# A change to a kernel

A Trainium2 kernel in Tile. Each change is traced through the code before it is run; then its result is given, and at the end why.

## The inputs

From the reference program:

~~~python
D_MODEL = 1024
BATCH = 1
SEQ = 1024
DEPTH = 2
CTX_LEN = 256
GRID_W = 64
EPS = 1e-6
SSD_HEADS = 16
SSD_HEAD_DIM = 64
SSD_WIDTH = SSD_HEADS * SSD_HEAD_DIM
SSD_GROUPS = 2
SSD_STATE = 128
SSD_CONV = 5
SSD_CHUNK = 128
SSD_XBC = SSD_WIDTH + 2 * SSD_GROUPS * SSD_STATE
DT_MIN = 0.001
DT_MAX = 0.1
ATT_HEADS = 8
ATT_KV_HEADS = 2
ATT_HEAD_DIM = 64
ATT_WIDTH = ATT_HEADS * ATT_HEAD_DIM
ATT_KV_WIDTH = ATT_KV_HEADS * ATT_HEAD_DIM
WINDOW = 128
ATT_BLOCK = 128
ROPE_BASE = 10000.0
CONV_WIDTH = 512
CONV_KERNEL = 31
MIX_WIDTH = SSD_WIDTH + ATT_WIDTH + CONV_WIDTH
IN_SIZES = (SSD_XBC, SSD_WIDTH, 2 * SSD_HEADS, ATT_WIDTH, ATT_KV_WIDTH, ATT_KV_WIDTH, ATT_WIDTH, 2 * CONV_WIDTH, CONV_WIDTH)
IN_WIDTH = sum(IN_SIZES)
kernel_name = 'hybrid_ssd_swa_conformer_prefix_block'
_drawn_inputs = setup_inputs
def setup_inputs(seed: int = 0) -> dict:
    key = jax.random.key(seed)
    ks = jax.random.split(key, 24)
    f32 = jnp.float32
    def nrm(k, shape, s):
        return jax.random.normal(k, shape, f32) * s
    u = jax.random.uniform(ks[10], (DEPTH, 2, SSD_HEADS), f32)
    dt0 = jnp.exp(u * (math.log(DT_MAX) - math.log(DT_MIN)) + math.log(DT_MIN))
    return {
        'x': nrm(ks[0], (BATCH, SEQ, D_MODEL), 1.0),
        'c': nrm(ks[1], (BATCH, D_MODEL), 1.0),
        'ctx': nrm(ks[2], (BATCH, CTX_LEN, D_MODEL), 1.0),
        'c_ctx': nrm(ks[3], (D_MODEL,), 1.0),
        'w_mod': nrm(ks[4], (DEPTH, D_MODEL, 3 * D_MODEL), 0.5 * D_MODEL ** -0.5),
        'b_mod': nrm(ks[5], (DEPTH, 3 * D_MODEL), 0.02),
        'norm_w': 1.0 + nrm(ks[6], (DEPTH, D_MODEL), 0.02),
        'w_in': nrm(ks[7], (DEPTH, D_MODEL, IN_WIDTH), D_MODEL ** -0.5),
        'ssd_conv_w': nrm(ks[8], (DEPTH, SSD_CONV, SSD_XBC), SSD_CONV ** -0.5),
        'ssd_conv_b': nrm(ks[9], (DEPTH, SSD_XBC), 0.02),
        'ssd_dt_bias': dt0 + jnp.log(-jnp.expm1(-dt0)),
        'ssd_a_log': jnp.log(jax.random.uniform(ks[11], (DEPTH, 2, SSD_HEADS), f32, 1.0, 16.0)),
        'ssd_d': 1.0 + nrm(ks[12], (DEPTH, SSD_HEADS), 0.1),
        'ssd_norm_w': 1.0 + nrm(ks[13], (DEPTH, SSD_WIDTH), 0.02),
        'attn_sink': nrm(ks[14], (DEPTH, ATT_HEADS), 0.5),
        'conv_dw_w': nrm(ks[15], (DEPTH, CONV_KERNEL, CONV_WIDTH), CONV_KERNEL ** -0.5),
        'conv_dw_b': nrm(ks[16], (DEPTH, CONV_WIDTH), 0.02),
        'conv_ln_w': 1.0 + nrm(ks[17], (DEPTH, CONV_WIDTH), 0.02),
        'conv_ln_b': nrm(ks[18], (DEPTH, CONV_WIDTH), 0.02),
        'conv_pw_w': nrm(ks[19], (DEPTH, CONV_WIDTH, CONV_WIDTH), CONV_WIDTH ** -0.5),
        'conv_pw_b': nrm(ks[20], (DEPTH, CONV_WIDTH), 0.02),
        'w_out': nrm(ks[21], (DEPTH, MIX_WIDTH, D_MODEL), MIX_WIDTH ** -0.5),
        'final_norm_w': 1.0 + nrm(ks[22], (D_MODEL,), 0.02),
    }
def setup_inputs(seed=0):
    import zlib
    import numpy as np
    out = dict(_drawn_inputs(seed))
    spreads = {}
    factors = {'ctx': 4.62,
     'norm_w': 6.397,
     'ssd_conv_b': 6.573,
     'ssd_d': 5.122,
     'ssd_norm_w': 8.0,
     'attn_sink': 8.0,
     'conv_dw_b': 8.0,
     'conv_ln_w': 8.0,
     'conv_ln_b': 8.0,
     'conv_pw_b': 8.0,
     'final_norm_w': 2.815}
    for name, (base, spread) in spreads.items():
        noise = np.random.default_rng([zlib.crc32(name.encode()), seed]).standard_normal(out[name].shape)
        drawn = base * np.exp(spread * noise) if base else spread * noise
        out[name] = jnp.asarray(drawn.astype(out[name].dtype))
    for name, factor in factors.items():
        out[name] = (out[name] * factor).astype(out[name].dtype)
    return out
~~~

## The kernel

This version passes the check below. Parts that the changes do not touch are left out, as marked.

~~~python
from contextlib import ExitStack
import numpy as np
import concourse.bass as bass
import concourse.tile as tile
from concourse import mybir
from concourse.masks import make_identity
F32 = mybir.dt.float32
F32R = mybir.dt.float32r
BF16 = mybir.dt.bfloat16
I32 = mybir.dt.int32
AF = mybir.ActivationFunctionType
ALU = mybir.AluOpType
PSUM = bass.MemoryType.PSUM
DRAM = bass.MemoryType.DRAM
P = 128
DEPTH = 2
SEQ = 1024
CTX = 256
T = SEQ + CTX
NCH = T // P
D = 1024
KD = D // P
EPS = 1e-6
NEG = -3.0e38
C_X, C_B, C_C, C_Z, C_DT = 0, 1024, 1280, 1536, 2560
C_Q, C_K, C_V, C_AG = 2592, 3104, 3232, 3360
C_VAL, C_GT, C_CG = 3872, 4384, 4896
CTXB = (0, 256)
LATB = ((256, 512), (768, 512))
ALLB = (CTXB,) + LATB
R_BMOD, R_NW, R_CW, R_CB, R_SNW, R_DWB, R_LNW, R_LNB, R_PWB = 0, 24, 32, 92, 104, 112, 116, 120, 124
TCARGS = dict(schedule_with_timeline_sim=True)
RA = 1340
NW = 4
NR = 4
# ... lines 36 to 38 left out
def build(tc, A, out, stop=None, dbg=None):
# ... lines 40 to 42 left out
    def pool(name, bufs=1, space=None, stack=es, side=None):
# ... lines 44 to 52 left out
    hp = pool("hp", 8)
    wp = pool("wp", NW)
    dp = pool("dram", 1, DRAM)
    pj = pool("pj", 2, PSUM)
    def f32(ap):
        return ap.bitcast(F32)
    def f32r(ap):
        return ap.bitcast(F32R)
    def mm(o, l, r, start=True, stop=True):
        nc.tensor.matmul(o, l, r, start=start, stop=stop)
    def flat(ap):
        return ap.rearrange("p a b -> p (a b)")
    ident = cp.tile([P, P], F32, name="ident")
# ... lines 66 to 86 left out
    vec1, vec2, alog, dtb, dvec, sinkv, nsink = [], [], [], [], [], [], []
# ... lines 88 to 90 left out
    ystat = cp.tile([P, 2, NCH], F32, name="ystat")
    xTd = [dp.tile([P, KD, T], F32, name=f"xT{l}") for l in range(DEPTH)]
    oTd = [dp.tile([P, 16, T], F32, name=f"oT{l}") for l in range(DEPTH)]
# ... lines 94 to 105 left out
        for q, ps in zip(qs, ps_list):
# ... lines 107 to 119 left out
    def h_tiles(l):
        if l not in hcur:
            hcur[l] = ([hp.tile([P, T], F32R, tag="hA", name=f"hh{d}") for d in range(KD)],
                       [hp.tile([P, T], F32R, tag="hB", name=f"hl{d}") for d in range(KD)])
        return hcur[l]
    def norm_h(l, off, n, xs, r, np_, tag, **kw):
        hi, lo = h_tiles(l)
        ci = 1 if off < CTX else 0
        for d in range(KD):
            h = hi[d][:, off:off + n]
            t = np_.tile([P, 512], F32, tag=tag, name="hn", **kw)[:, 0:n]
            nc.vector.scalar_tensor_tensor(out=t, in0=xs[d], scalar=gmod[l][:, d, ci:ci + 1], in1=r, op0=ALU.mult, op1=ALU.mult)
            nc.scalar.activation(out=h, in_=t, func=AF.Identity, bias=shift(l, d, ci))
            nc.vector.scalar_tensor_tensor(out=lo[d][:, off:off + n], in0=t, scalar=shift(l, d, ci), in1=f32(h), op0=ALU.add, op1=ALU.subtract)
    def rsqrt(t, ms, count):
        y, x, a, b = (t[:, i, :] for i in range(4))
        nc.vector.tensor_scalar(out=x, in0=ms, scalar1=1.0 / count, scalar2=EPS, op0=ALU.mult, op1=ALU.add)
        nc.vector.tensor_scalar(out=y.bitcast(I32), in0=x.bitcast(I32), scalar1=-0.5, scalar2=1597463007.0, op0=ALU.mult, op1=ALU.add)
        for _ in range(4):
            nc.vector.scalar_tensor_tensor(out=a, in0=y, scalar=-0.5, in1=y, op0=ALU.mult, op1=ALU.mult)
            nc.vector.tensor_tensor(out=b, in0=a, in1=x, op=ALU.mult)
            nc.vector.scalar_tensor_tensor(out=y, in0=b, scalar=1.5, in1=y, op0=ALU.add, op1=ALU.mult)
        return y
    class SumSq:
        def __init__(self, np_, n, bufs=3):
            self.np_, self.n, self.acc, self.new, self.bufs = np_, n, None, None, bufs
        def add(self, ap):
            sq = self.np_.tile([P, 512], F32, tag="sq", name="sq", bufs=self.bufs)
            s = sq[:, 0:self.n]
            nc.scalar.activation(out=s, in_=ap, func=AF.Square)
            if self.acc is None:
                self.acc = s
                return
            if self.new is not None:
                nc.gpsimd.tensor_tensor(out=self.acc, in0=self.acc, in1=self.new, op=ALU.add)
            self.new = s
        def rsqrt(self, ps, count):
            nb = self.n // P
            nc.gpsimd.tensor_tensor(out=self.acc, in0=self.acc, in1=self.new, op=ALU.add)
            for i in range(nb):
# ... lines 160 to 167 stand in the diff
    with ExitStack() as st:
        ip = pool("init", 1, None, st)
# ... lines 170 to 173 left out
        nc.sync.dma_start(out=r3[0:8], in_=A["c"].rearrange("b (r p) -> (b r) p", p=P))
        nc.sync.dma_start(out=r3[8:16], in_=A["c_ctx"].rearrange("(r p) -> r p", p=P))
# ... lines 176 to 182 left out
        for part in (1, 0):
# ... lines 184 to 188 left out
        pt = tr()
# ... lines 190 to 197 left out
        def vectors(l):
# ... lines 199 to 213 left out
            pt = tr()
            nc.tensor.transpose(pt[:, 0:128], r1, ident)
            nc.tensor.transpose(pt[:, 128:252], r2, ident[0:124, 0:124])
            v1 = cp.tile([P, P], F32, name=f"vec1_{l}")
# ... lines 218 to 238 left out
        xraw = [hp.tile([P, T], F32, tag="hB", name=f"xr{d}") for d in range(KD)]
        hi, lo = h_tiles(0)
# ... lines 241 to 243 left out
        for off, n in ALLB:
# ... lines 245 to 249 left out
            rb = pj.tile([P, 512], F32, tag="pj", name="rb")
# ... lines 251 to 254 left out
            for d in range(KD):
                pt = tr()
                for i in range(n // P):
                    nc.tensor.transpose(pt[:, i * P:(i + 1) * P], xtok[off // P + i][:, d * P:(d + 1) * P], ident)
                per = D // n
# ... lines 260 to 266 left out
        for part in (1, 0):
# ... lines 268 to 276 left out
        for off, n in ALLB:
            ci = 1 if off < CTX else 0
            for d in range(KD):
                h, x = hi[d][:, off:off + n], xch[off, d]
                g = gmod[0][:, d, ci:ci + 1]
                nc.scalar.activation(out=h, in_=x, func=AF.Identity, scale=g, bias=shift(0, d, ci))
                if d % 2 or d == 6:
                    eng = nc.gpsimd if d % 2 else nc.vector
                    nc.vector.tensor_scalar(out=x, in0=x, scalar1=g, scalar2=shift(0, d, ci), op0=ALU.mult, op1=ALU.add)
                    eng.tensor_tensor(out=lo[d][:, off:off + n], in0=x, in1=f32(h), op=ALU.subtract)
                else:
# ... lines 288 to 293 stand in the diff
            hi = wp.tile([P, 4, P], F32R, tag="wh", name="wh")
# ... lines 295 to 301 stand in the diff
        units = []
        for u in range(2):
            def dmas(raw, u=u):
                o = 0
                for c0, w in cols:
                    nc.sync.dma_start(out=raw[:, :, o:o + w], in_=v[:, u * 4:u * 4 + 4, c0:c0 + w])
                    o += w
            units.append(split_unit(dmas, m))
        return units
    def load_wo(l, d):
        w = A["w_out"][l]
        c = slice(d * P, (d + 1) * P)
        v = w.rearrange("(k p) c -> p k c", p=P)
        units = []
        for u in range(4):
            def dmas(raw, u=u):
                if u == 2:
                    for g in range(2):
                        r0 = 1024 + g * 256
                        nc.sync.dma_start(out=raw[g * 64:(g + 1) * 64, :, :], in_=w[r0:r0 + 256, c].rearrange("(r p) c -> p r c", p=64))
                else:
                    nc.sync.dma_start(out=raw, in_=v[:, u * 4:u * 4 + 4, c])
            units.append(split_unit(dmas))
        return units
    def gemm1(units, rh, rl, n, m=P, order=None):
        ps = pj.tile([P, 512], F32, tag="pj", name="pj")
        o = ps[0:m, 0:n]
        ks = order or list(range(len(units) * 4))
        for k in ks:
            wh, wl = units[k // 4]
            h, w_ = rh(k), wh[:, k % 4, 0:m]
            mm(o, w_, h, start=(k == ks[0]), stop=False)
            mm(o, w_, rl(k), start=False, stop=False)
            mm(o, wl[:, k % 4, 0:m], h, start=False, stop=(k == ks[-1]))
        return o
    def gemm(l, units, blocks, use, m=P):
# ... lines 338 to 343 stand in the diff
        def tick(self):
            if not self.todo and self.prev is None:
                return
            ps = pj.tile([P, 512], F32, tag="pj", name="pm")
            if self.prev is not None:
                l, m, mr = self.prev
                self.prev = None
                mm(ps[:, 256:258], mr, sel2)
                nc.scalar.activation(out=modT[l][:, m, :], in_=ps[:, 256:258], func=AF.Identity, bias=vec1[l][:, R_BMOD + m:R_BMOD + m + 1])
                if m == 15:
                    scale_vec(l)
            if self.todo:
                l, m = self.todo.pop(0)
                us = []
                for u in range(2):
                    with tc.high_priority(WAHEAD):
                        t = wp.tile([P, 4, P], F32, tag="wr", name="wm", bufs=NR)
                        nc.sync.dma_start(out=t, in_=A["w_mod"][l].rearrange("(k p) c -> p k c", p=P)[:, u * 4:u * 4 + 4, m * P:(m + 1) * P])
                    us.append(t)
                for k in range(KD):
                    j = k % 4
                    mm(ps[32 * j:32 * j + 32, 0:P], sc32[:, k, :], us[k // 4][:, k % 4, :], start=(k < 4), stop=(k >= 4))
                mr = self.mp.tile([P, P], F32, tag="mr", name="mr", bufs=2)
                nc.scalar.activation(out=mr, in_=ps[:, 0:P], func=AF.Copy)
                self.prev = (l, m, mr)
    def ssd_section(l, last):
        v1 = vec1[l]
        gblocks = LATB if last else ALLB
        with ExitStack() as st:
            sp = pool(f"sd{l}", 1, None, st)
            pp = pool(f"sdp{l}", 1, PSUM, st)
# ... lines 375 to 387 stand in the diff
                nc.tensor.transpose(pdt[:, c * 32:(c + 1) * 32], dtr[0:32, c * P:(c + 1) * P], ident[0:32, 0:32])
            def d1(name, keep=False, dt_=F32):
# ... lines 390 to 441 left out
            for g in range(2):
# ... lines 443 to 445 left out
                for c0, t in ((0, cs), (48, ld)):
# ... lines 447 to 451 left out
                    nc.vector.tensor_tensor(out=q[2], in0=x, in1=q[1], op=ALU.subtract)
                nc.gpsimd.memset(qq[:, :, 96:P], -1.0)
                lt = sp.tile([P, T], BF16, tag=f"L{g}", name="L")
                for b0 in range(0, NCH, 4):
                    nb = min(4, NCH - b0)
                    pr = pp.tile([P, 1024], BF16, tag="sm", name="pr", bufs=3)
                    for c in range(b0, b0 + nb):
                        nc.tensor.transpose(pr[:, (c - b0) * P:(c - b0 + 1) * P], qq[:, c, :], identb)
                    nc.scalar.activation(out=lt[:, b0 * P:(b0 + nb) * P], in_=pr[:, 0:nb * P], func=AF.Copy)
# ... lines 461 to 488 stand in the diff
                gl = ra("gl")
                nc.gpsimd.memset(gl[:, 0:15], 0.0)
                nc.gpsimd.memset(gl[:, 271:301], 0.0)
                nc.gpsimd.memset(gl[:, 1325:1340], 0.0)
                hi, lo = hcur[l]
                for off, n in gblocks:
                    h, lw = (lambda k: hi[k][:, off:off + n]), (lambda k: lo[k][:, off:off + n])
                    sg = sp.tile([P, 512], F32, tag="sz", name="sg", bufs=3)
                    nc.scalar.activation(out=sg[:, 0:n], in_=gemm1(wg, h, lw, n), func=AF.Tanh, scale=0.5)
# ... lines 498 to 500 left out
                def taps():
                    for off, n in gblocks:
                        u0 = off if off < CTX else off + 30
                        u = sp.tile([P, 512], F32, tag="u", name="u", bufs=2)[:, 0:n]
                        nc.scalar.activation(out=u, in_=gl[:, u0:u0 + n], func=AF.Identity, scale=vec2[l][:, 0, j:j + 1], bias=v1[:, R_DWB + j:R_DWB + j + 1])
                        for t in range(1, 31):
                            g_, w_ = gl[:, u0 + t:u0 + t + n], vec2[l][:, t, j:j + 1]
                            nc.vector.scalar_tensor_tensor(out=u, in0=g_, scalar=w_, in1=u, op0=ALU.mult, op1=ALU.add)
                        nc.sync.dma_start(out=uTd[l][:, j, off:off + n], in_=u)
# ... lines 510 to 516 stand in the diff
                    ps = sm()
                    for c in range(b0, b0 + nb):
                        nc.tensor.transpose(ps[:, (c - b0) * P:(c - b0 + 1) * P], bt[:, c * P:(c + 1) * P], ident)
                    nc.scalar.activation(out=flat(btok[:, b0:b0 + nb, :]), in_=ps[:, 0:nb * P], func=AF.Copy)
                ct = conv5(C_C + g * P, 10 + g, sp.tile([P, T], F32, tag="ct", name="ct"))
# ... lines 522 to 529 left out
            def inputs(i):
                xk = [sp.tile([P, 2, 256], F32, tag="xk", name="xk", bufs=7) for _ in range(5)]
                for jj in range(2):
                    acc = conv5(C_X + (2 * i + jj) * P, 2 * i + jj)
# ... lines 534 to 541 left out
            def half(i, xk):
# ... lines 543 to 600 left out
                for si, (cf, cb) in enumerate(steps):
# ... lines 602 to 607 left out
                    if si < 9:
                        stp = sm()
                        for d, c in ((0, cf), (1, cb)):
                            xs = sp.tile([P, 256], F32, tag="xs", name="xs", bufs=2)
# ... lines 612 to 636 left out
            while mod.todo or mod.prev:
                mod.tick()
    def att_section(l, last):
        SW = [i ^ 16 for i in range(32)]
# ... lines 641 to 646 stand in the diff
            KH = [sa.tile([P, T], F32R, name=f"kh{g}") for g in range(2)]
            KL = [sa.tile([P, T], F32R, name=f"kl{g}") for g in range(2)]
            qt = sa.tile([P, 4, T], F32, name="qt")
            vtok = sa.tile([P, NCH, P], F32, name="vtok")
            with ExitStack() as st2:
# ... lines 652 to 654 left out
                nc.sync.dma_start(out=cos, in_=A["rope_cos"])
# ... lines 656 to 666 left out
                def use_k(off, n, ps):
                    kb = sb.tile([P, 512], F32, tag="kb", name="kb")
                    rope(kb[:, 0:n], off, n, ps)
                    cols = slice(off, off + n)
                    for g in range(2):
                        a, b = slice(g * 64, g * 64 + 64), slice(64 - g * 64, 128 - g * 64)
                        nc.scalar.activation(out=KH[g][a, cols], in_=kb[a, 0:n], func=AF.Copy)
                        nc.scalar.activation(out=KH[g][b, cols], in_=kb[a, 0:n], func=AF.Copy)
                        nc.vector.tensor_tensor(out=KL[g][a, cols], in0=kb[a, 0:n], in1=f32(KH[g][a, cols]), op=ALU.subtract)
                        nc.vector.tensor_tensor(out=KL[g][b, cols], in0=kb[a, 0:n], in1=f32(KH[g][a, cols]), op=ALU.subtract)
                gemm(l, load_w(l, ((C_K, P),)), ALLB, use_k)
# ... lines 678 to 684 stand in the diff
                gemm(l, load_w(l, ((C_V, P),)), ALLB, use_v)
                for r in range(4):
# ... lines 687 to 704 stand in the diff
                for g in range(2):
                    a, b = slice(g * 64, g * 64 + 64), slice(64 - g * 64, 128 - g * 64)
                    t = sp.tile([P, 4, P], F32R, tag="Q", name="Q", bufs=3)
                    nc.scalar.activation(out=t[a], in_=qt[a, :, nb_], func=AF.Copy)
                    nc.vector.tensor_tensor(out=t[b], in0=qt[a, :, nb_], in1=f32(t[a]), op=ALU.subtract)
                    Q.append(t)
# ... lines 711 to 713 left out
                sm_ = sums[:, 2, :]
                op = pp.tile([P, 512], F32, tag="o", name="o")
# ... lines 716 to 723 stand in the diff
                        for i in mpos:
                            mm(ss[:, i, :], identb, mask_lt if kb[i] < n else mask_gt, start=False, stop=True)
                        j = g * 4 + r
                        s = flat(ss[:, 0:nk, :])
                        nc.vector.tensor_reduce(out=ns[:, j:j + 1], in_=s, axis=mybir.AxisListType.X, op=ALU.max)
                        nc.vector.tensor_scalar(out=nm[:, j:j + 1], in0=ns[:, j:j + 1], scalar1=-0.125, scalar2=nsink[l][:, j:j + 1], op0=ALU.mult, op1=ALU.min)
                        p = sp.tile([P, 5, P], F32, tag="p", name="p", bufs=6)
# ... lines 731 to 737 stand in the diff
                        if i % 2:
                            nc.vector.tensor_copy(out=ptt, in_=pt)
                        else:
                            nc.scalar.activation(out=ptt, in_=pt, func=AF.Copy)
                        mm(op[g * 64:(g + 1) * 64, :], vtok[:, b, g * 64:(g + 1) * 64], ptt, start=(i == 0), stop=(i == nk - 1))
                nc.vector.tensor_tensor(out=ns, in0=sinkv[l], in1=nm, op=ALU.add)
# ... lines 744 to 750 stand in the diff
                        mm(rb[g * 64:(g + 1) * 64, r * P:(r + 1) * P], sm_[:, j:j + 1].to_broadcast([P, 64]), ident)
                rs = sp.tile([P, 512], F32, tag="ptt", name="rs", bufs=2)
                nc.scalar.activation(out=rs, in_=rb, func=AF.Copy)
                nc.vector.tensor_tensor(out=qt[:, :, nb_], in0=op.rearrange("p (a b) -> p a b", b=P), in1=rs.rearrange("p (a b) -> p a b", b=P), op=ALU.mult)
            def att_gate(off, n):
                for r in range(4):
                    w = load_w(l, ((C_AG + r * 64, 64), (C_AG + 256 + r * 64, 64)))
                    def use_g(off, n, ps, r=r):
                        sz = sp.tile([P, 512], F32, tag="sg", name="sz", bufs=SG)
                        nc.scalar.activation(out=sz[:, 0:n], in_=ps, func=AF.Tanh, scale=0.5)
                        nc.vector.scalar_tensor_tensor(out=sz[:, 0:n], in0=sz[:, 0:n], scalar=1.0, in1=ps, op0=ALU.add, op1=ALU.mult)
                        nc.gpsimd.tensor_tensor(out=sz[:, 0:n], in0=qt[:, r, off:off + n], in1=sz[:, 0:n], op=ALU.mult)
                        nc.sync.dma_start(out=oTd[l][:, 8 + r, off:off + n], in_=sz[:, 0:n])
                    gemm(l, w, ((off, n),), use_g)
            def z_gate(J):
                w = load_w(l, ((C_Z + J * P, P),))
                acc = sacc[0]
                if J % 4 == 0:
                    acc = sacc[0] = sp.tile([P, T], F32, tag="acc", name="acc")
                def use_z(off, n, ps):
                    sz = sp.tile([P, 512], F32, tag="sg", name="sz", bufs=SG)[:, 0:n]
                    y = sp.tile([P, 512], F32, tag="sg", name="y", bufs=SG)[:, 0:n]
                    nc.sync.dma_start(out=y, in_=yTd[l][:, J, off:off + n])
                    nc.scalar.activation(out=sz, in_=ps, func=AF.Tanh, scale=0.5)
                    nc.vector.scalar_tensor_tensor(out=sz, in0=sz, scalar=1.0, in1=ps, op0=ALU.add, op1=ALU.mult)
                    nc.gpsimd.tensor_tensor(out=y, in0=y, in1=sz, op=ALU.mult)
                    nc.sync.dma_start(out=oTd[l][:, J, off:off + n], in_=y)
                    ac = acc[:, off:off + n]
                    if J % 4 == 0:
                        nc.scalar.activation(out=ac, in_=y, func=AF.Square)
                    else:
                        nc.scalar.activation(out=sz, in_=y, func=AF.Square)
                        nc.gpsimd.tensor_tensor(out=ac, in0=ac, in1=sz, op=ALU.add)
# ... lines 784 to 796 stand in the diff
                nc.gpsimd.tensor_tensor(out=sm1, in0=us[:, 0, :], in1=us[:, 1, :], op=ALU.add)
                nc.gpsimd.tensor_tensor(out=sm1, in0=sm1, in1=us[:, 2, :], op=ALU.add)
                nc.gpsimd.tensor_tensor(out=sm1, in0=sm1, in1=us[:, 3, :], op=ALU.add)
                pm = pj.tile([P, 512], F32, tag="pj", name="pm")[:, 0:n]
                mm(pm, ones, sm1)
                for k in range(4):
                    nc.vector.scalar_tensor_tensor(out=us[:, k, :], in0=pm, scalar=-1.0 / 512, in1=us[:, k, :], op0=ALU.mult, op1=ALU.add)
# ... lines 804 to 887 stand in the diff
                xs = []
# ... lines 889 to 895 stand in the diff
                    ss.add(xb)
                    xs.append(xb)
                ps = pp.tile([P, 512], F32, tag="ms", name="ms")
# ... lines 899 to 908 stand in the diff
                            nc.tensor.transpose(pt[:, d * P:(d + 1) * P], xs[q * 4 + d][:, i * P:(i + 1) * P], ident)
                        c = slice(q * 512, q * 512 + 512)
                        if q:
                            nc.vector.scalar_tensor_tensor(out=ot[:, c], in0=pt, scalar=r[:, i:i + 1], in1=fnw[:, c], op0=ALU.mult, op1=ALU.mult)
                        else:
                            nc.scalar.activation(out=ot[:, c], in_=pt, func=AF.Copy, scale=r[:, i:i + 1])
# ... lines 915 to 943 stand in the diff
            for d in range(KD):
                nc.sync.dma_start(out=dbg["h"][d], in_=f32(hcur[l][0][d]))
        if stop == (l, "h"):
            break
# ... lines 948 to 957 stand in the diff
        lo_, hi_, c0 = dbg["orange"]
        nc.sync.dma_start(out=dbg["o"][:, lo_:hi_, c0:T], in_=oTd[dbg.get("layer", 0)][:, lo_:hi_, c0:T])
    es.close()
def rope_tables():
# ... lines 962 to 964 left out
    row, col = t // 64, t % 64
# ... lines 966 to 979 left out
def kernel(**inputs):
# ... lines 981 to 983 left out
    arrays, A = {}, {}
# ... lines 985 to 987 left out
    for n, a in feeds.items():
        arrays[n] = a
        A[n] = nc.dram_tensor(n, a.shape, mybir.dt.from_np(a.dtype), kind="ExternalInput").ap()
# ... lines 991 to 995 left out
~~~

## The check

Each version is built for the chip and then run in the instruction-level simulator with its race detector on. The run must end, and the outputs must be finite and agree with the reference within bounds. A version can fail by a data race, a semaphore race, a deadlock, NaN or inf, wrong values, a read of memory that it has not written, or a refusal by the build. The simulator fills memory that was never written with NaN and refuses most reads of bytes that still belong to an earlier tile. Tile gives a tile its slot at its first write; tiles of one tag take their slots in the order in which the code first writes them, while other ready work may be reordered; a deadlock over slots is found when the kernel is built.

## Change 1, to the kernel above

~~~diff
--- before.py
+++ after.py
@@ -160,8 +160,8 @@
                 mm(ps[:, i:i + 1], self.acc[:, i * P:(i + 1) * P], ones[:, 0:1])
             t = self.np_.tile([P, 4, 4], F32, tag="nt", name="nt", bufs=2)
             return rsqrt(t[:, :, 0:nb], ps[:, 0:nb], count)
-        def rows(self, ps, count):
-            r = self.rsqrt(ps, count)
+        def rows(self, ps, count, cols=None):
+            r = self.rsqrt(ps if cols is None else cols, count)
             for i in range(self.n // P):
                 mm(ps[:, i * P:(i + 1) * P], r[:, i:i + 1].to_broadcast([P, P]), ident)
             return ps[:, 0:self.n]
@@ -288,6 +288,7 @@
                     nc.vector.scalar_tensor_tensor(out=x, in0=x, scalar=g, in1=f32(h), op0=ALU.mult, op1=ALU.subtract)
                     nc.scalar.activation(out=lo[d][:, off:off + n], in_=x, func=AF.Identity, bias=shift(0, d, ci))
         vectors(1)
+    low_eng = [nc.gpsimd]
     def split_unit(dmas, m=P, w=4):
         with tc.high_priority(WAHEAD):
             raw = wp.tile([P, 4, P], F32, tag="wr", name="wr", bufs=NR)
@@ -295,7 +296,7 @@
             lo = wp.tile([P, 4, P], F32R, tag="wl", name="wl")
             dmas(raw)
             nc.scalar.activation(out=hi[:, :, 0:m], in_=raw[:, :, 0:m], func=AF.Copy)
-            nc.gpsimd.tensor_tensor(out=lo[:, :, 0:m], in0=raw[:, :, 0:m], in1=f32(hi[:, :, 0:m]), op=ALU.subtract)
+            low_eng[0].tensor_tensor(out=lo[:, :, 0:m], in0=raw[:, :, 0:m], in1=f32(hi[:, :, 0:m]), op=ALU.subtract)
         return hi, lo
     def load_w(l, cols, m=P):
         v = A["w_in"][l].rearrange("(k p) c -> p k c", p=P)
@@ -338,6 +339,30 @@
         hi, lo = hcur[l]
         for off, n in blocks:
             use(off, n, gemm1(units, lambda k: hi[k][:, off:off + n], lambda k: lo[k][:, off:off + n], n, m))
+    def stage(l, off, n, ops, ks, raw_tile, row_tile):
+        v1 = vec1[l]
+        rows = {}
+        for k in ks:
+            if k < 8 and k // 4 not in rows:
+                ps = row_tile()
+                for i in range(n // P):
+                    c = off // P + i
+                    mm(ps[:, i * P:(i + 1) * P], ystat[:, k // 4, c:c + 1].to_broadcast([P, P]), ident)
+                rows[k // 4] = ps[:, 0:n]
+            raw = raw_tile()[:, 0:n]
+            nc.gpsimd.dma_start(out=raw, in_=oTd[l][:, k, off:off + n])
+            f = 1.0 if k < 8 else 0.5
+            if k < 8:
+                nc.vector.scalar_tensor_tensor(out=raw, in0=raw, scalar=v1[:, R_SNW + k:R_SNW + k + 1], in1=rows[k // 4], op0=ALU.mult, op1=ALU.mult)
+            hi, lo = ops[k]
+            nc.scalar.activation(out=hi, in_=raw, func=AF.Copy, scale=f)
+            nc.vector.scalar_tensor_tensor(out=lo, in0=raw, scalar=f, in1=f32(hi), op0=ALU.mult, op1=ALU.subtract)
+    def hp_ops():
+        res = []
+        for k in range(16):
+            t = hp.tile([P, T], F32R, tag="hA" if k < 8 else "hB", name="hx")
+            res.append((t[:, 0:512], t[:, 512:1024]))
+        return res
     class Modulation:
         def __init__(self, todo, mp):
             self.todo, self.mp, self.prev = list(todo), mp, None
@@ -375,13 +400,42 @@
             def sm():
                 return pp.tile([P, 512], F32, tag="sm", name="sm", bufs=3)
             mod = Modulation([(0, m) for m in range(16, 24)] + [(1, m) for m in range(24)] if l == 0 else [], sp)
+            w = load_w(l, ((C_DT, 32),), m=32)
+            def use_dt(off, n, ps):
+                nc.scalar.activation(out=dtr[0:32, off:off + n], in_=ps, func=AF.Copy)
             def ra(name):
                 return sp.tile([P, RA], F32, tag="ra", name=name, bufs=NRA)
-            w = load_w(l, ((C_DT, 32),), m=32)
+            def conv5_parts(col, j, dst=None):
+                raw = ra("raw")
+                nc.gpsimd.memset(raw[:, 0:2], 0.0)
+                nc.gpsimd.memset(raw[:, 258:262], 0.0)
+                nc.gpsimd.memset(raw[:, 1286:1288], 0.0)
+                w = load_w(l, ((col, P),))
+                dst = raw if dst is None else dst
+                def use(off, n, ps):
+                    o = off + 2 if off < CTX else off + 6
+                    nc.scalar.activation(out=raw[:, o:o + n], in_=ps, func=AF.Copy)
+                    i0, o0, n = {0: (0, 0, 256), 256: (260, 256, 510), 768: (770, 766, 514)}[off]
+                    acc = sp.tile([P, 516], F32, tag="ac", name="acc", bufs=2)[:, 0:n]
+                    nc.scalar.activation(out=acc, in_=raw[:, i0:i0 + n], func=AF.Identity, scale=v1[:, R_CW + j:R_CW + j + 1], bias=v1[:, R_CB + j:R_CB + j + 1])
+                    for t in range(1, 5):
+                        cw = R_CW + 12 * t + j
+                        nc.vector.scalar_tensor_tensor(out=acc, in0=raw[:, i0 + t:i0 + t + n], scalar=v1[:, cw:cw + 1], in1=acc, op0=ALU.mult, op1=ALU.add)
+                    d = dst[:, o0:o0 + n]
+                    nc.scalar.activation(out=d, in_=acc, func=AF.Tanh)
+                    nc.vector.scalar_tensor_tensor(out=d, in0=d, scalar=1.0, in1=acc, op0=ALU.add, op1=ALU.mult)
+                return dst, lambda blocks: gemm(l, w, blocks, use)
+            def conv5(col, j, dst=None):
+                dst, part = conv5_parts(col, j, dst)
+                part(ALLB)
+                mod.tick()
+                return dst
             dtr = ra("dtr")
-            def use_dt(off, n, ps):
-                nc.scalar.activation(out=dtr[0:32, off:off + n], in_=ps, func=AF.Copy)
-            gemm(l, w, ALLB, use_dt, m=32)
+            gemm(l, w, ALLB[0:2], use_dt, m=32)
+            bt0, bt0_part = conv5_parts(C_B, 8)
+            bt0_part(ALLB[0:2])
+            gemm(l, w, ALLB[2:], use_dt, m=32)
+            bt0_part(ALLB[2:])
             mod.tick()
             pdt = sm()
             for c in range(NCH):
@@ -461,28 +515,6 @@
                 nc.scalar.dma_start(out=csd[l][g].rearrange("a d f h t -> (a d f h) t"), in_=lt[0:48, :])
                 L.append(lt)
             ecs3, ws3, cd3 = v3(ecs), v3(ws), v3(cd)
-            def conv5(col, j, dst=None):
-                raw = ra("raw")
-                nc.gpsimd.memset(raw[:, 0:2], 0.0)
-                nc.gpsimd.memset(raw[:, 258:262], 0.0)
-                nc.gpsimd.memset(raw[:, 1286:1288], 0.0)
-                w = load_w(l, ((col, P),))
-                dst = raw if dst is None else dst
-                def use(off, n, ps):
-                    o = off + 2 if off < CTX else off + 6
-                    nc.scalar.activation(out=raw[:, o:o + n], in_=ps, func=AF.Copy)
-                    i0, o0, n = {0: (0, 0, 256), 256: (260, 256, 510), 768: (770, 766, 514)}[off]
-                    acc = sp.tile([P, 516], F32, tag="ac", name="acc", bufs=2)[:, 0:n]
-                    nc.scalar.activation(out=acc, in_=raw[:, i0:i0 + n], func=AF.Identity, scale=v1[:, R_CW + j:R_CW + j + 1], bias=v1[:, R_CB + j:R_CB + j + 1])
-                    for t in range(1, 5):
-                        cw = R_CW + 12 * t + j
-                        nc.vector.scalar_tensor_tensor(out=acc, in0=raw[:, i0 + t:i0 + t + n], scalar=v1[:, cw:cw + 1], in1=acc, op0=ALU.mult, op1=ALU.add)
-                    d = dst[:, o0:o0 + n]
-                    nc.scalar.activation(out=d, in_=acc, func=AF.Tanh)
-                    nc.vector.scalar_tensor_tensor(out=d, in0=d, scalar=1.0, in1=acc, op0=ALU.add, op1=ALU.mult)
-                gemm(l, w, ALLB, use)
-                mod.tick()
-                return dst
             def conv_gemm(j):
                 wg = load_w(l, ((C_GT + j * P, P),))
                 wv = load_w(l, ((C_VAL + j * P, P),))
@@ -510,7 +542,7 @@
                 return taps
             groups = {}
             def bc_group(g):
-                bt = conv5(C_B + g * P, 8 + g)
+                bt = conv5(C_B + g * P, 8 + g) if g else bt0
                 btok = sp.tile([P, NCH, P], F32, tag="btok", name="btok")
                 for b0 in range(0, NCH, 4):
                     nb = min(4, NCH - b0)
@@ -641,6 +673,7 @@
         SG = 3
         v1 = vec1[l]
         qblocks = LATB if last else ALLB
+        first = []
         with ExitStack() as st:
             sa = pool(f"ata{l}", 1, None, st)
             pp = pool(f"atp{l}", 1, PSUM, st)
@@ -678,7 +711,7 @@
                 def use_v(off, n, ps):
                     vt = sb.tile([P, 512], F32, tag="kb", name="vt")
                     nc.scalar.activation(out=vt[:, 0:n], in_=ps, func=AF.Copy)
-                    pt = pp.tile([P, 512], F32, tag="pt", name="pt")
+                    pt = pp.tile([P, 512], F32, tag="pt", name="pt", bufs=2)
                     for i in range(n // P):
                         nc.tensor.transpose(pt[:, i * P:(i + 1) * P], vt[:, i * P:(i + 1) * P], ident)
                     nc.vector.tensor_copy(out=flat(vtok[:, off // P:(off + n) // P, :]), in_=pt[:, 0:n])
@@ -687,18 +720,26 @@
                     w = load_w(l, ((C_Q + r * 64, 64), (C_Q + 256 + r * 64, 64)))
                     gemm(l, w, qblocks, lambda off, n, ps, r=r: rope(qt[:, r, off:off + n], off, n, ps))
             sp = pool(f"atc{l}", 1, None, st)
+            strips = flat(pp.tile([P, 3, 512], F32, name="strips"))
+            cols = [strips[:, 1280 + 16 * i:1296 + 16 * i] for i in range(3)]
+            nstrip = [0]
+            def strip():
+                i = nstrip[0] % 2
+                nstrip[0] += 1
+                return i, strips[:, 640 * i:640 * i + 640].rearrange("p (a b) -> p a b", b=P)
             def core(n):
                 if n < 2:
                     kb = [0, 1]
                 else:
                     kb = [0, 1] + ([n - 1] if n > 2 else []) + [n] + ([n + 1] if n < NCH - 1 else [])
                 mpos = [i for i, b in enumerate(kb) if b >= 2 and b != n]
-                runs = []
-                for i, b in enumerate(kb):
-                    if runs and runs[-1][0] + runs[-1][2] == b and runs[-1][2] < 4 and i // 4 == runs[-1][1] // 4:
-                        runs[-1][2] += 1
-                    else:
-                        runs.append([b, i, 1])
+                runs = [[], []]
+                for si, rn in enumerate(runs):
+                    for i, b in enumerate(kb):
+                        if rn and rn[-1][0] + rn[-1][2] == b and (5 * si + i) % 4:
+                            rn[-1][2] += 1
+                        else:
+                            rn.append([b, i, 1])
                 nk = len(kb)
                 nb_ = slice(n * P, (n + 1) * P)
                 Q = []
@@ -716,8 +757,8 @@
                 for g in range(2):
                     pr = []
                     for r in range(4):
-                        ss = pp.tile([P, 5, P], F32, tag="s", name="s", bufs=2)
-                        for b, i, cnt in runs:
+                        si, ss = strip()
+                        for b, i, cnt in runs[si]:
                             for ki, K in enumerate((KH[g], KL[g])):
                                 fin = ki == 1 and not any(x in range(i, i + cnt) for x in mpos)
                                 mm(flat(ss[:, i:i + cnt, :]), Q[g][:, r, :], K[:, b * P:(b + cnt) * P], start=(ki == 0), stop=fin)
@@ -731,7 +772,7 @@
                         nc.scalar.activation(out=flat(p[:, 0:nk, :]), in_=s, func=AF.Exp, scale=0.125, bias=nm[:, j:j + 1], accum_out=sm_[:, j:j + 1])
                         pr.append(p)
                     for i, b in enumerate(kb):
-                        pt = pp.tile([P, 512], F32, tag="pt", name="pt")
+                        pt = pp.tile([P, 512], F32, tag="pt", name="pt", bufs=2)
                         for r in range(4):
                             nc.tensor.transpose(pt[:, r * P:(r + 1) * P], pr[r][:, i, :], ident)
                         ptt = sp.tile([P, 512], F32, tag="ptt", name="ptt", bufs=2)
@@ -744,7 +785,7 @@
                 nc.scalar.activation(out=ns, in_=ns, func=AF.Exp)
                 nc.vector.tensor_tensor(out=sm_, in0=sm_, in1=ns, op=ALU.add)
                 nc.vector.reciprocal(out=sm_, in_=sm_)
-                rb = pp.tile([P, 512], F32, tag="pt", name="rb")
+                rb = pp.tile([P, 512], F32, tag="pt", name="rb", bufs=2)
                 for r in range(4):
                     for g in range(2):
                         j = g * 4 + r
@@ -784,13 +825,13 @@
                 gemm(l, w, qblocks, use_z)
                 if J % 4 == 3:
                     c0 = qblocks[0][0] // P
-                    ps = pj.tile([P, 512], F32, tag="pj", name="pz")
+                    ps = cols[2]
                     for c in range(c0, NCH):
                         mm(ps[:, c:c + 1], acc[:, c * P:(c + 1) * P], ones[:, 0:1])
                     t = sp.tile([P, 4, NCH], F32, tag="nt", name="yn", bufs=2)
                     nc.vector.tensor_copy(out=ystat[:, J // 4, c0:], in_=rsqrt(t[:, :, c0:], ps[:, c0:NCH], 512))
             sacc = [None]
-            def conv_tail(off, n):
+            def conv_norm(bi, off, n):
                 us = sp.tile([P, 4, 512], F32, tag="us", name="us")[:, :, 0:n]
                 nc.sync.dma_start(out=us, in_=uTd[l][:, :, off:off + n])
                 sm1 = sp.tile([P, 512], F32, tag="sq", name="sq", bufs=3)[:, 0:n]
@@ -804,84 +845,87 @@
                 ss = SumSq(sp, n)
                 for k in range(4):
                     ss.add(us[:, k, :])
-                r = ss.rows(pj.tile([P, 512], F32, tag="pj", name="pv"), 512)
+                r = ss.rsqrt(cols[bi % 2], 512)
+                pv = pj.tile([P, 512], F32, tag="pj", name="pv")[:, 0:n]
+                for i in range(n // P):
+                    mm(pv[:, i * P:(i + 1) * P], r[:, i:i + 1].to_broadcast([P, P]), ident)
+                for k in range(4):
+                    nc.vector.tensor_tensor(out=us[:, k, :], in0=us[:, k, :], in1=pv, op=ALU.mult)
                 for k in range(4):
                     th = sp.tile([P, 512], F32, tag="sq", name="th", bufs=3)[:, 0:n]
-                    nc.vector.tensor_tensor(out=us[:, k, :], in0=us[:, k, :], in1=r, op=ALU.mult)
                     nc.scalar.activation(out=us[:, k, :], in_=us[:, k, :], func=AF.Identity, scale=v1[:, R_LNW + k:R_LNW + k + 1], bias=v1[:, R_LNB + k:R_LNB + k + 1])
                     nc.scalar.activation(out=th, in_=us[:, k, :], func=AF.Tanh)
                     nc.vector.scalar_tensor_tensor(out=us[:, k, :], in0=th, scalar=1.0, in1=us[:, k, :], op0=ALU.add, op1=ALU.mult)
+                return us
+            def conv_gate(m, off, n, sg):
                 hi, lo = hcur[l]
+                w = load_w(l, ((C_CG + m * P, P),))
+                ps = gemm1(w, lambda k: hi[k][:, off:off + n], lambda k: lo[k][:, off:off + n], n)
+                nc.scalar.activation(out=sg, in_=ps, func=AF.Tanh, scale=0.5)
+                nc.vector.scalar_tensor_tensor(out=sg, in0=sg, scalar=1.0, in1=ps, op0=ALU.add, op1=ALU.mult)
+            def conv_out(m, off, n, us, sg):
+                pw = wp.tile([P, 4, P], F32, tag="wr", name="pw", bufs=NR)
+                nc.sync.dma_start(out=pw, in_=A["conv_pw_w"][l].rearrange("(k p) c -> p k c", p=P)[:, :, m * P:(m + 1) * P])
+                po = pj.tile([P, 512], F32, tag="pj", name="po")[:, 0:n]
+                for k in range(4):
+                    mm(po, pw[:, k, :], us[:, k, :], start=(k == 0), stop=(k == 3))
+                nc.vector.scalar_tensor_tensor(out=sg, in0=po, scalar=v1[:, R_PWB + m:R_PWB + m + 1], in1=sg, op0=ALU.add, op1=ALU.mult)
+                nc.sync.dma_start(out=oTd[l][:, 12 + m, off:off + n], in_=sg)
+            def conv_tail(off, n, us):
                 for m in range(4):
-                    w = load_w(l, ((C_CG + m * P, P),))
-                    ps = gemm1(w, lambda k: hi[k][:, off:off + n], lambda k: lo[k][:, off:off + n], n)
                     sg = sp.tile([P, 512], F32, tag="sg", name="sg", bufs=SG)[:, 0:n]
-                    nc.scalar.activation(out=sg, in_=ps, func=AF.Tanh, scale=0.5)
-                    nc.vector.scalar_tensor_tensor(out=sg, in0=sg, scalar=1.0, in1=ps, op0=ALU.add, op1=ALU.mult)
-                    pw = wp.tile([P, 4, P], F32, tag="wr", name="pw", bufs=NR)
-                    nc.sync.dma_start(out=pw, in_=A["conv_pw_w"][l].rearrange("(k p) c -> p k c", p=P)[:, :, m * P:(m + 1) * P])
-                    po = pj.tile([P, 512], F32, tag="pj", name="po")[:, 0:n]
-                    for k in range(4):
-                        mm(po, pw[:, k, :], us[:, k, :], start=(k == 0), stop=(k == 3))
-                    nc.vector.scalar_tensor_tensor(out=sg, in0=po, scalar=v1[:, R_PWB + m:R_PWB + m + 1], in1=sg, op0=ALU.add, op1=ALU.mult)
-                    nc.sync.dma_start(out=oTd[l][:, 12 + m, off:off + n], in_=sg)
+                    conv_gate(m, off, n, sg)
+                    conv_out(m, off, n, us, sg)
+            def rest():
+                zs = list(range(8))
+                per = 8 // len(qblocks)
+                for bi, (off, n) in enumerate(qblocks[:-1]):
+                    us = conv_norm(bi, off, n)
+                    for _ in range(per):
+                        z_gate(zs.pop(0))
+                        yield
+                    conv_tail(off, n, us)
                     yield
-            def filler():
-                for J in range(8):
+                off, n = qblocks[-1]
+                us = conv_norm(len(qblocks) - 1, off, n)
+                for J in zs:
                     z_gate(J)
                     yield
-                for off, n in qblocks:
-                    yield from conv_tail(off, n)
-            fl = filler()
-            blocks = list(qblocks)
+                for blk in qblocks:
+                    att_gate(*blk)
+                    yield
+                acc = sp.tile([P, T], F32, tag="acc", name="acc")
+                sgs = [acc[:, 0:n], acc[:, n:2 * n]] + [sp.tile([P, 512], F32, tag="sq", name="sgl", bufs=3) for _ in range(2)]
+                for m in range(4):
+                    conv_gate(m, off, n, sgs[m])
+                ops = hp_ops()
+                stage(l, 256, 512, ops, range(16), lambda: flat(sp.tile([P, 5, P], F32, tag="p", name="raw", bufs=6)),
+                      lambda: pp.tile([P, 512], F32, tag="pt", name="rg", bufs=2))
+                for m in range(4):
+                    conv_out(m, off, n, us, sgs[m])
+                first.extend(ops)
+            fl = rest()
             for n in range(2 if last else 0, NCH):
                 with tc.high_priority(AHEAD):
                     core(n)
                 next(fl, None)
-                next(fl, None)
-                if (n + 1) * P == sum(blocks[0]):
-                    att_gate(*blocks.pop(0))
             for _ in fl:
                 pass
-    def out_section(l, last):
-        blocks = LATB if last else ALLB
-        v1 = vec1[l]
+        return first
+    def out_section(l, last, o0):
         RX = 9
+        low_eng[0] = nc.vector
         with ExitStack() as st:
             sp = pool(f"ou{l}", 1, None, st)
             pp = pool(f"oup{l}", 2, PSUM, st)
-            def slots(off, n, where):
-                res = []
-                if n < 512:
-                    for _ in range(8):
-                        t = sp.tile([P, 2, 512], F32R, tag="ho", name="ho", bufs=16)
-                        res += [t[:, 0, :].rearrange("p (a b) -> p a b", a=2), t[:, 1, :].rearrange("p (a b) -> p a b", a=2)]
-                elif where == "ho":
-                    for _ in range(16):
-                        res.append(sp.tile([P, 2, 512], F32R, tag="ho", name="ho", bufs=16))
-                else:
-                    for k in range(16):
-                        t = hp.tile([P, T], F32R, tag="hA" if k < 8 else "hB", name="hx")
-                        res.append(t[:, 0:1024].rearrange("p (a b) -> p a b", a=2))
-                return res
             def ring(name):
                 return sp.tile([P, 512], F32, tag="rx", name=name, bufs=RX)
-            def stage(off, n, ops, ks):
-                rows = []
-                for g in range(2):
-                    ps = pp.tile([P, 512], F32, tag="ms", name="rg")
-                    for i in range(n // P):
-                        c = off // P + i
-                        mm(ps[:, i * P:(i + 1) * P], ystat[:, g, c:c + 1].to_broadcast([P, P]), ident)
-                    rows.append(ps[:, 0:n])
-                for k in ks:
-                    raw = sp.tile([P, 512], F32, tag="raw", name="raw", bufs=4)[:, 0:n]
-                    nc.gpsimd.dma_start(out=raw, in_=oTd[l][:, k, off:off + n])
-                    f = 1.0 if k < 8 else 0.5
-                    if k < 8:
-                        nc.vector.scalar_tensor_tensor(out=raw, in0=raw, scalar=v1[:, R_SNW + k:R_SNW + k + 1], in1=rows[k // 4], op0=ALU.mult, op1=ALU.mult)
-                    nc.scalar.activation(out=ops[k][:, 0, :], in_=raw, func=AF.Copy, scale=f)
-                    nc.vector.scalar_tensor_tensor(out=ops[k][:, 1, :], in0=raw, scalar=f, in1=f32(ops[k][:, 0, :]), op0=ALU.mult, op1=ALU.subtract)
+            def raw_tile():
+                return sp.tile([P, 512], F32, tag="raw", name="raw", bufs=4)
+            def row_tile():
+                return pp.tile([P, 512], F32, tag="ms", name="rg")
+            def ho():
+                return sp.tile([P, 2, 512], F32R, tag="ho", name="ho", bufs=16)
             def products(off, n, ops, ks):
                 ci = 1 if off < CTX else 0
                 ss = SumSq(sp, n)
@@ -889,7 +933,7 @@
                 for d in range(KD):
                     xb = ring("xb")[:, 0:n]
                     nc.sync.dma_start(out=xb, in_=xTd[l][:, d, off:off + n])
-                    ps = gemm1(load_wo(l, d), lambda k: ops[k][:, 0, :], lambda k: ops[k][:, 1, :], n, order=ks)
+                    ps = gemm1(load_wo(l, d), lambda k: ops[k][0], lambda k: ops[k][1], n, order=ks)
                     nc.vector.scalar_tensor_tensor(out=xb, in0=ps, scalar=gate(l, d, ci), in1=xb, op0=ALU.mult, op1=ALU.add)
                     if not last:
                         nc.sync.dma_start(out=xTd[l + 1][:, d, off:off + n], in_=xb)
@@ -899,10 +943,10 @@
                 return xs, ss.rsqrt(ps, D) if last else ss.rows(ps, D)
             def finish(off, n, xs, r):
                 if not last:
-                    norm_h(l + 1, off, n, xs, r, sp, "rx", bufs=RX)
+                    norm_h(l + 1, off, n, xs, r, sp, "raw", bufs=4)
                     return
                 for i in range(n // P):
-                    ot = flat(f32(sp.tile([P, 2, 512], F32R, tag="ho", name="ot", bufs=16)))
+                    ot = hp.tile([P, T], F32, tag="hA", name="ot")[:, 0:D]
                     for q in range(2):
                         pt = pp.tile([P, 512], F32, tag="pt", name="pt", bufs=4)
                         for d in range(4):
@@ -915,29 +959,36 @@
                             nc.gpsimd.tensor_tensor(out=ot[:, c], in0=ot[:, c], in1=fnw[:, c], op=ALU.mult)
                     t0 = off - CTX + i * P
                     nc.sync.dma_start(out=out[0, t0:t0 + P, :], in_=ot)
-            ks = list(range(8)) + list(range(12, 16)) + list(range(8, 12))
+            ks = list(range(16))
             if last:
-                o0, o1 = slots(256, 512, "ho"), slots(768, 512, "hp")
-                stage(256, 512, o0, ks)
-                stage(768, 512, o1, ks)
+                o1 = [ho() for _ in ks]
+                o1 = [(t[:, 0, :], t[:, 1, :]) for t in o1]
+                stage(l, 768, 512, o1, ks, raw_tile, row_tile)
                 r0 = products(256, 512, o0, ks)
-                fnw = flat(f32(sp.tile([P, 2, 512], F32R, tag="ho", name="fnw", bufs=16)))
+                fnw = hp.tile([P, T], F32, tag="hB", name="fnw")[:, 0:D]
                 nc.scalar.dma_start(out=fnw, in_=A["final_norm_w"].partition_broadcast(P))
                 finish(256, 512, *r0)
                 r1 = products(768, 512, o1, ks)
                 finish(768, 512, *r1)
             else:
-                o0, oc = slots(256, 512, "hp"), slots(0, 256, "ho")
-                stage(256, 512, o0, ks)
-                stage(0, 256, oc, ks)
+                oc = []
+                for _ in range(8):
+                    t = ho()
+                    oc += [(t[:, i, 0:256], t[:, i, 256:512]) for i in range(2)]
+                stage(l, 0, 256, oc, ks, raw_tile, row_tile)
+                o1 = [ho() for _ in range(8)]
+                o1 = [(t[:, 0, :], t[:, 1, :]) for t in o1]
+                stage(l, 768, 512, o1, ks[:8], raw_tile, row_tile)
                 r0 = products(256, 512, o0, ks)
-                o1 = slots(768, 512, "ho")
-                stage(768, 512, o1, ks)
+                hi, lo = h_tiles(l + 1)
+                o1 += [(hi[d][:, 768:T], lo[d][:, 768:T]) for d in range(KD)]
                 finish(256, 512, *r0)
                 rc = products(0, 256, oc, ks)
+                stage(l, 768, 512, o1, ks[8:], raw_tile, row_tile)
                 finish(0, 256, *rc)
                 r1 = products(768, 512, o1, ks)
                 finish(768, 512, *r1)
+        low_eng[0] = nc.gpsimd
     for l in range(DEPTH):
         last = l == DEPTH - 1
         if "h" in dbg and l == dbg.get("layer", 0):
@@ -948,10 +999,10 @@
         ssd_section(l, last)
         if stop == (l, "ssd"):
             break
-        att_section(l, last)
+        first = att_section(l, last)
         if stop == (l, "att"):
             break
-        out_section(l, last)
+        out_section(l, last, first)
         if stop == (l, "out"):
             break
     if "o" in dbg:
~~~

### Trace

1. Hunks in order.
   - `rows` gains an optional `cols`.
   - `low_eng` picks the engine of the weight low part.
   - `stage` becomes global, and `hp_ops` takes 16 hp tiles (tags hA, hB).
   - `conv5` is split into `conv5_parts` and hoisted. Its B group 0 runs between the dt blocks, and `bc_group(0)` uses `bt0`.
   - In attention, `first` is returned, tag `pt` gets 2 buffers, and tag `s` becomes one 3-bank tile `strips` that also holds `cols`. `runs` is per strip.
   - The filler becomes `rest`, the conv tail is split up, and staging of block 256 moves to the end of attention.
   - The out section takes `o0`, uses ho for `oc` and `o1`, uses hp for `ot`, `fnw` and half of `o1`, and `norm_h` uses tag `raw`.

2. PSUM count in attention. `strips` takes 3 banks, `pt` 2, `o` 1, `pj` 2: 8. Before it was 4 + 1 + 1 + 2 = 8. The out section has `ms` 2, `pt` 4, `pj` 2, also 8. Both fit.

3. Does a matmul cross a bank? Strip 0 is columns 0–639, strip 1 is 640–1279. For si=0 the test `(5 * si + i) % 4` breaks at i=4, column 512. For si=1 it breaks at i=3, column 640+384=1024. The longest runs are 4 and 3 blocks, each inside one bank. `strip()` returns `si` with its view, and `runs[si]` matches it.

4. Written bits. A start clears the whole bank in its quadrants, so a block that a mask matmul with `start=False` adds to after the runs must belong to the last started run of its bank.
   - n=5, kb=[0,1,4,5,6], mpos=[2,4]. Strip 0: runs i=0–1 and 2–3 in bank 0, i=4 in bank 1. Block 2 belongs to the last started run of bank 0 and block 4 to that of bank 1.
   - Strip 1: i=0–1 and i=2 in bank 1, i=3–4 in bank 2. Both masked blocks are again in the last run.
   - n=3: strip 0 has 0–3 and 4, strip 1 has 0–2 and 3–4. Good.
   - n=2: mpos=[3]; strip 1 starts i=3 alone in bank 2. Good.
   - n=9: kb=[0,1,8,9], mpos=[2]; strip 1 has 0–1, 2, then 3 in bank 2. Block 2 keeps its bits.

5. Can the other strip or `cols` clear a bit mid-group? Strip 0 block 4 shares bank 1 with strip 1, and `cols` (1280–1327) shares bank 2 with strip 1. In issue order each strip finishes its hi, lo and mask matmuls before the next strip starts. The `cols` matmuls are single start/stop products, so losing their bits harms nothing. The dangerous case, a filler start scheduled between a core's hi and lo matmul, would need Tile to reorder two PE writes to one bank of `strips`, and these keep queue order. Both operands, Q and K, are complete before the hi matmul of a steady core, the mask is constant, and the core has the higher priority. So nothing printed leaves the lo matmul unready once the hi one is issued. Queue order is all that binds two PE writes, which is enough except across row tiles.

6. Bank collisions: DVE may reduce strip 1 while ACT exponentiates strip 0, both touching bank 1. The single tile `strips` makes them accesses of one tensor, where Tile serializes any same-bank pair of two engines. It costs time only.

7. `cols` width: z uses `ps[:, c:c+1]` with c up to 9, under 16. conv_norm writes at most 4 columns. 1280+48=1328 is inside 1536. Later `rsqrt` reads exactly the written columns.

8. The hoisted conv. dt weights hold 2 `wh`/`wl` slots and B weights 2 more, 4 = NW, and neither gemm asks for a fifth. Block 256 writes raw 262–773 and its taps read 260–773, where 260–261 come from the memset at 258. Block 768 reads from 770; the in-place result of block 256 ends at 765. Splitting the calls keeps that order. `use_dt` binds `dtr` before its first call. `bt0` keeps one `ra` slot longer; NRA and the order of group calls are among left-out lines. One `mod.tick` disappears, and the closing while loop drains the rest.

9. Generator against cores, l=0. per=2, so the yields are 3+3 for blocks 0 and 256, then 4 for z 4–7: 10. Cores 0–9 give 10 calls, so `att_gate` begins only after the last core. l=1: 5+4=9 yields against 8 cores, also safe. `qt` is final before the gates.

10. Who writes what `stage(l, 256, ...)` reads? k<8 from all z_gates; k 8–11 from `att_gate` over all blocks; k 12–15 from conv_tail of block 256, which is never `qblocks[-1]`. `ystat` is filled at J=3 and J=7. Only block 768's conv_out comes later, and its readers are in the out section. This ordering question closes at `for bi, (off, n) in enumerate(qblocks[:-1])`.

11. Slots there. `sgs` takes acc 0–511 and 512–1023 of 1280, plus two of three `sq` tiles. No sq tile is requested before conv_out. `us` has one slot, and block 256's is finished before the last conv_norm. Stage raws are `p` tiles of 640 columns, cut to 512. The two row tiles fit `pt` bufs 2. hx tiles replace hh/hl after their last readers, `conv_gate(3)` and the gates; conv_out does not read them.

12. Out section, l=0. `oc` uses 8 ho tiles, halves 0–255 and 256–511; `o1` uses 8 more: 16. `h_tiles(1)` is first written by `finish(256)`, after `products(256)` releases hx. `stage(..., ks[8:])` writes hi/lo columns 768–1279, `products(768)` reads them, and `finish(768)` overwrites them afterwards. finish of 256 and 0 touch 256–767 and 0–255. With 8 `xb` of 9 rx live and `hn` in the four raw slots, nothing is starved: raw users finish on their own.

13. Out section, l=1: `o1` uses 16 ho. `fnw` (hB) and `ot` (hA) come after o0's products, and [P,T] covers 1024 columns. `ks` is natural order, while `load_wo` unit 2 still serves k 8–11, matching oTd. gemm1 starts at ks[0]=0 and stops at 15.

14. Operand rules: VectorE `tensor_tensor` on SBUF operands at partition 0 is legal. `in1=pv` and `in1=rows[...]` are each the only PSUM input. GpSimd never receives `strips`. The `gpsimd.dma_start` keeps F32.

15. Weighing: no fault followed from the printed lines. The riskiest new access is the shared-bank accumulation in `strips`; the break test `(5 * si + i) % 4` and the per-strip issue order close it. What stays open is the unseen NRA. The forecast is a pass.

Verdict before the run: it passes the check (chance of passing: 77 in 100).

### Result

The version passed the check.

## Why change 1 passed

A near version deadlocked:

~~~text
DeadlockException: Deadlock detected!
Tile xb_21810 (needed by I-21811, InstDMACopy from kernel.py::935) is waiting for a slot of tag 'rx' of pool 'ou1' (bufs=9); all of that tag's slots are held by xb_21010, xb_21089, xb_21168, xb_21248, xb_21328, xb_21408, xb_21488, xb_21568, xb_21731.
Tile fnw_21669 (needed by I-21670, InstDMACopy from kernel.py::969) is waiting for a slot of tag 'ho' of pool 'ou1' (bufs=16); all of that tag's slots are held by ho_20912, ho_20913, ho_20914, ho_20915, ho_20916, ho_20917, ho_20918, ho_20919, ho_20920, ho_20921, ho_20922, ho_20923, ho_20924, ho_20925, ho_20926, ho_20927.
[cut]
~~~

From that version to this one:

~~~diff
--- before.py
+++ after.py
@@ -925,6 +925,6 @@
             def row_tile():
                 return pp.tile([P, 512], F32, tag="ms", name="rg")
-            def ho(name="ho"):
-                return sp.tile([P, 2, 512], F32R, tag="ho", name=name, bufs=16)
+            def ho():
+                return sp.tile([P, 2, 512], F32R, tag="ho", name="ho", bufs=16)
             def products(off, n, ops, ks):
                 ci = 1 if off < CTX else 0
@@ -947,5 +947,5 @@
                     return
                 for i in range(n // P):
-                    ot = flat(f32(ho("ot")))
+                    ot = hp.tile([P, T], F32, tag="hA", name="ot")[:, 0:D]
                     for q in range(2):
                         pt = pp.tile([P, 512], F32, tag="pt", name="pt", bufs=4)
@@ -966,5 +966,5 @@
                 stage(l, 768, 512, o1, ks, raw_tile, row_tile)
                 r0 = products(256, 512, o0, ks)
-                fnw = flat(f32(ho("fnw")))
+                fnw = hp.tile([P, T], F32, tag="hB", name="fnw")[:, 0:D]
                 nc.scalar.dma_start(out=fnw, in_=A["final_norm_w"].partition_broadcast(P))
                 finish(256, 512, *r0)
~~~

The tightest place is the last layer of `out_section`. `o1 = [ho() for _ in ks]` takes all 16 `ho` slots, and they stay held until the gemms of `products(768, 512, o1, ks)`. That call needs eight `xb` tiles from `RX = 9`, while the eight of block 256 stay live until `finish(256, 512, *r0)` has transposed them. `finish` needs `fnw` and `ot`.

In the near version both came from `ho`, giving a cycle: `fnw` waits for `o1`, `o1` for the second product, that product for an `rx` slot, and the slot for `finish`, which waits for `fnw`. The message shows it: `fnw_21669` waits on 16 held `ho` slots, and `xb_21810` on nine held `xb` tiles, likely eight of block 256 plus `xb_21731` of block 768.

Here `fnw` uses tag `hB` and `ot` tag `hA` of `hp`. Those slots held `o0`, whose last readers are in `products(256, 512, o0, ks)`, and that needs nothing from `finish`. At F32 each tile has T = 1280 columns, enough for `[:, 0:D]`, D = 1024.

The deciding rule, a slot is free only once its tile's readers are done, comes from the message together with the code's order.

The trace in hindsight. Step 13 decided it: `fnw` and `ot` take `hp` slots only "after o0's products". It counts 16 `ho` for `o1`, but never sets out the cycle through the nine `rx` slots, the risk that the near version hit; step 12 weighs `rx` for layer 0 only. 

The pass settles one doubt. It is the longer-held `ra` slot under the unseen `NRA` (steps 8 and 15), which rested on left-out lines: a deadlock over slots is found when the kernel is built, and the build went through.

To carry over. When a scratch tile moves to another tag, check that the tiles filling that tag can be released without the step that needs the scratch tile, and follow any second ring, here `rx`, that could close the loop.
